# A change to a kernel

A Trainium2 kernel in raw Bass. Each change is traced through the code before it is run; then its result is given, and at the end why.

## The inputs

From the reference program:

~~~python
D_MODEL = 1024
BATCH = 1
SEQ = 1024
DEPTH = 1
DEC_BATCH = 8
DEC_SEQ = 16
PAST_LEN = 512
CHUNK = 64
MIX_W = D_MODEL // 2
N_BRANCH = 4
CONV_W = 4
EPS = 1e-6
S5_GROUP = 16
S5_GROUPS = MIX_W // S5_GROUP
S5_STATE = 64
GDN_HEADS = 4
GDN_DK = MIX_W // GDN_HEADS
GDN_DV = MIX_W // GDN_HEADS
LRU_BLOCKS = 8
LRU_BW = MIX_W // LRU_BLOCKS
LRU_C = 8.0
SSD_HEADS = 8
SSD_HEADDIM = MIX_W // SSD_HEADS
SSD_GROUPS = 2
SSD_STATE = 128
SSD_CONV_DIM = MIX_W + 2 * SSD_GROUPS * SSD_STATE
N_EXPERTS = 16
N_EXPERT_GROUPS = 4
EXPERTS_PER_GROUP = N_EXPERTS // N_EXPERT_GROUPS
TOP_K = 2
D_EXPERT = D_MODEL // 2
MOE_BLOCK = 128
IN_SPLITS = (MIX_W, 3 * MIX_W, MIX_W, GDN_HEADS, GDN_HEADS, MIX_W, MIX_W, MIX_W, SSD_CONV_DIM, SSD_HEADS, N_BRANCH * D_MODEL)
IN_COLS = sum(IN_SPLITS)
kernel_name = 'hybrid_streaming_encoder_step'
~~~

The reference program's inputs, by name, type and shape:

~~~text
x_prompt: float32 [1, 1024, 1024]
x_sample: float32 [8, 16, 1024]
c_prompt: float32 [1, 1024]
c_sample: float32 [8, 1024]
state_s5_re: float32 [1, 8, 32, 64]
state_s5_im: float32 [1, 8, 32, 64]
state_gdn: float32 [1, 8, 4, 128, 128]
cache_gdn_conv: float32 [1, 8, 3, 1536]
state_lru: float32 [1, 8, 512]
cache_lru_conv: float32 [1, 8, 3, 512]
state_ssd: float32 [1, 8, 8, 64, 128]
cache_ssd_conv: float32 [1, 8, 3, 1024]
norm_mix_w: float32 [1, 1024]
norm_moe_w: float32 [1, 1024]
norm_final_w: float32 [1024]
w_ada: float32 [1, 1024, 6144]
b_ada: float32 [1, 6144]
w_in: float32 [1, 1024, 9232]
s5_a_re: float32 [1, 32, 64]
s5_a_im: float32 [1, 32, 64]
s5_b_re: float32 [1, 32, 64, 16]
s5_b_im: float32 [1, 32, 64, 16]
s5_c_re: float32 [1, 32, 16, 64]
s5_c_im: float32 [1, 32, 16, 64]
s5_log_dt: float32 [1, 32]
s5_d: float32 [1, 512]
s5_w_glu: float32 [1, 512, 512]
gdn_conv_w: float32 [1, 4, 1536]
gdn_a_log: float32 [1, 4]
gdn_dt_bias: float32 [1, 4]
gdn_norm_w: float32 [1, 128]
lru_conv_w: float32 [1, 4, 512]
lru_conv_b: float32 [1, 512]
lru_w_a: float32 [1, 8, 64, 64]
lru_b_a: float32 [1, 512]
lru_w_x: float32 [1, 8, 64, 64]
lru_b_x: float32 [1, 512]
lru_lambda: float32 [1, 512]
ssd_conv_w: float32 [1, 4, 1024]
ssd_conv_b: float32 [1, 1024]
ssd_a_log: float32 [1, 8]
ssd_dt_bias: float32 [1, 8]
ssd_d: float32 [1, 8]
ssd_norm_w: float32 [1, 512]
w_branch: float32 [1, 4, 512, 1024]
w_out: float32 [1, 1024, 1024]
router_w: float32 [1024, 16]
router_bias: float32 [16]
moe_w_gate: float32 [1, 16, 1024, 512]
moe_w_up: float32 [1, 16, 1024, 512]
moe_w_down: float32 [1, 16, 512, 1024]
~~~

## The kernel

This version passes the check below. Parts that the changes do not touch are left out, as marked.

~~~python
import itertools
from contextlib import ExitStack
import numpy as np
import concourse.bass as bass
from concourse import mybir
F32 = mybir.dt.float32
ALU = mybir.AluOpType
ACT = mybir.ActivationFunctionType
AX = mybir.AxisListType
P = 128
D = 1024
KD = D // P
NP_TOK, NSEQ, SLEN = 1024, 8, 16
T = NP_TOK + NSEQ * SLEN
N3 = T // 3
NT = T // P
# ... lines 17 to 19 left out
NE = 16
BLK = 32
NGB = ((2 * T + NE * (BLK - 1)) // BLK + 3) // 4
# ... lines 23 to 30 left out
TWO_PI_LO = float(2 * np.pi - 6.28125)
ROUND = 12582912.0
# ... lines 33 to 35 left out
_cst("ident", P); _cst("ones", P); _cst("eps", 1)
CST_FIRST = 2 * P + 1
_cst("level", 7 * P)
_cst("neg_prompt", P); _cst("neg_sample", P); _cst("last", P); _cst("row", NSEQ); _cst("tri", 16)
_cst("token", NT); _cst("block", NB); _cst("before", NE)
# ... lines 41 to 44 left out
for _n, _w in (("norm_mix", 8), ("norm_moe", 8), ("norm_final", 8), ("b_ada", 48), ("s5_d", 16), ("gdn_conv", 48),
               ("gdn_norm", 1), ("lru_conv", 16), ("lru_conv_b", 4), ("lru_b_a", 4), ("lru_b_x", 4), ("lru_lambda", 4),
               ("ssd_conv", 32), ("ssd_conv_b", 8), ("ssd_d", 4), ("ssd_norm", 4), ("s5_re", 16), ("s5_im", 16),
               ("s5_dt", 16), ("alog", 1), ("dtb", 1), ("rbias", NE), ("lru_h0", 32), ("s5_x0r", 128), ("s5_x0i", 128)):
# ... lines 49 to 120 left out
    after, slots = {}, {}
# ... lines 122 to 124 left out
            after.setdefault(UNIT[slots[slot]], []).append(n)
        slots[slot] = (a, p, hs[-1])
    after[UNIT[("zb", 0, 1)]].append(LOOP_UNITS + 3)
    return after
VISITS_AFTER = visits_after()
SLICES = [(640, 512), (128, 512), (0, 128)]
CHUNK_AT = [t0 + P * c for t0, w in SLICES for c in range(w // P)]
# ... lines 132 to 138 stand in the diff
def slot_count(a, g):
    n = 0
    for x, y, s in LOADS:
        if s == SLOT[(a, g)]:
            n += 1
        if (x, y) == (a, g):
            return n
# ... lines 146 to 154 left out
        last = c == NT - 1
# ... lines 156 to 177 left out
        last = c == NT - 1
# ... lines 179 to 201 left out
def build(nc, A):
    with ExitStack() as ctx:
        def sb(name, shape):
            return ctx.enter_context(nc.sbuf_tensor(name, shape, F32))
        def sem(name):
            return ctx.enter_context(nc.semaphore(name))
# ... lines 208 to 224 left out
        arena = sb("arena", [P, ARENA])
        psum = ctx.enter_context(nc.psum_tensor("psum", [P, 8 * 512], F32))
        def cut(start, n):
            assert start + n <= ARENA
            return arena[:, start:start + n]
# ... lines 230 to 237 left out
        X = cut(R0, KD * T).rearrange("p (k t) -> p k t", k=KD)
        def bank(b, n=512, w=1):
            return psum[:, 512 * b:512 * b + n]
        def pset(s):
            return psum[:, 1536 * s:1536 * (s + 1)].rearrange("p (b c) -> p b c", b=3)[:, :, 0:N3]
        def tri3(ap):
            return ap.rearrange("p (b c) -> p b c", b=3)
        def c_(name, a=0, n=None):
            o, w = CST[name]
            return cst[:, o + a:o + a + (w if n is None else n)]
        def v_(name, a=0, n=1):
            return vec[:, VEC[name][0] + a:VEC[name][0] + a + n]
        ident, ones = c_("ident"), c_("ones")
# ... lines 251 to 260 left out
        s_dve = sem("s_dve"); s_act = sem("s_act")
# ... lines 262 to 286 left out
        m_route = sem("m_route"); m_turn = sem("m_turn")
# ... lines 288 to 301 left out
            def then(self, ins, s=None):
                s = self.own if s is None else s
                self.tell(ins, s)
                self.eng.wait_ge(s, self.n[s.name])
# ... lines 306 to 355 left out
        late_partial = [c_("level", NQ4 * j, NQ4) for j in range(3)]
# ... lines 357 to 408 left out
        E0 = 35328
        osq = [cut(31232 + 512 * i, 512) for i in range(2)]
        oacc = [cut(31232 + 512 * (2 + i), 512) for i in range(2)]
        ors, ort = cut(31232 + 512 * 4, 512), cut(31232 + 512 * 5, 512)
        olg = cut(31232 + 512 * 6, 512)
        res_tmp = cut(31232 + 512 * 7, P)
        assert 31232 + 512 * 7 + P <= MRG0
        G0 = E0 + 4 * T + P
# ... lines 417 to 423 stand in the diff
        posf, posi = hist[:, 20:38], hist[:, 40:58].bitcast(INT)
        idxi = hist[:, 60:60 + NGB].bitcast(INT)
        ecol = hist[0:16, 100:110]
        slot_h, slot_s, slot_r = [hist[:, 112 + 18 * i:130 + 18 * i] for i in range(3)]
        dstf = small[:, 72:72 + 2 * NGB].rearrange("p (a j) -> p a j", j=NGB)
        dsti = small[:, 72 + 2 * NGB:72 + 3 * NGB].bitcast(INT)
        erow = hist[0:1, 170:170 + 2 * NB].rearrange("p (a j) -> p a j", j=NB)
# ... lines 431 to 474 left out
        def hd(ap, h):
            return ap.rearrange("p (h t) -> p h t", h=h)
        def over(ap, n):
            return ap.unsqueeze(2).to_broadcast([ap.shape[0], ap.shape[1], n])
# ... lines 479 to 511 left out
        def dve_recip(V, name, m, rs, rt):
            freed(V.eng, name, m)
            V.then(nc.vector.reciprocal(rs, rt), s_recip)
# ... lines 515 to 544 left out
        def dve_conv(V, n, d, dst, wname, wt, ntile, bias=None):
# ... lines 546 to 786 left out
        def dve_residual(V, u, i, m):
            V.eng.wait_ge(o_fill, u + 1)
            t0, w = SLICES[i]
            ps, x = bank(u % 4), X[:, m, t0:t0 + w]
# ... lines 791 to 799 left out
            V.then(nc.vector.tensor_tensor(t, ps[:, w:].rearrange("p (b t) -> p b t", t=SLEN),
                                           over(g[:, 1:9], SLEN), ALU.mult))
# ... lines 802 to 810 left out
        def _(sp):
# ... lines 812 to 814 left out
            for i in range(4):
                sp.dma_start(X[:, 2 * i:2 * i + 2, :], A["xT"][:, 2 * i:2 * i + 2, :]).then_inc(s_x[i], 16)
# ... lines 817 to 928 left out
            for i, (t0, w) in enumerate(SLICES):
                sp.dma_start(X[:, :, t0:t0 + w], A["xT"][:, :, t0:t0 + w]).then_inc(s_x[i], 16)
# ... lines 931 to 999 left out
        def _(pe):
            pe.wait_ge(s_const, 16 * 3)
            pe.wait_ge(o_acc, KD)
            for c in range(NT):
                last = nc.tensor.matmul(bank(0)[:, c:c + 1], acc_a[:, P * c:P * (c + 1)], ones[:, 0:1], start=True, stop=True)
# ... lines 1005 to 1014 left out
            for n in range(3):
                for j in range(3):
                    c = 3 * n + j
                    last = nc.tensor.matmul(bank(3 + n)[:, P * j:P * (j + 1)], rs_a[:, c:c + 1].to_broadcast([P, P]), ident,
# ... lines 1019 to 1066 left out
            def spread(dst, r, t0):
                g = slice(r // 32 * 32, r // 32 * 32 + 32)
                return nc.tensor.matmul(dst, ident[g, r:r + 1].to_broadcast([32, P]), rows[g, t0:t0 + P], start=True, stop=True)
# ... lines 1070 to 1076 left out
            for c in range(NT):
# ... lines 1078 to 1091 left out
                nc.tensor.transpose(bank(2)[:, 0:96], rows[0:96, t0:t0 + P], ident[0:96, 0:96]).then_inc(c_bc, 1)
# ... lines 1093 to 1097 left out
                for h in range(GH):
                    nc.tensor.transpose(bank(5)[:, hs[h]], ck(4 + h), ident)
# ... lines 1100 to 1103 left out
                for h in range(GH):
                    last = nc.tensor.transpose(bank(2)[:, hs[h]], ck(8 + h), ident)
# ... lines 1106 to 1122 left out
                for lv, steps in enumerate(STEPS[c], 1):
# ... lines 1124 to 1151 left out
                    for f in range(2):
                        if lv > 1:
                            pe.wait_ge(c_x, 2 * at - 1 + f)
                        for e in range(2):
                            last = nc.tensor.transpose(bank(3 + f)[:, hs[e]], gXT[2 * f + e], ident)
# ... lines 1157 to 1167 left out
                    for i in range(steps):
# ... lines 1169 to 1178 left out
                        if lv == SOLVE - 1 and not sample and i == 0:
                            pe.wait_ge(c_lk, n + 2)
                            for f in range(2):
                                for e in range(2):
                                    last = nc.tensor.transpose(bank(3 + f)[:, hs[e]], cLK[SOLVE % 2][:, hs[2 * f + e]], ident)
# ... lines 1184 to 1216 left out
                else:
                    for a in hs:
                        nc.tensor.matmul(bank(5)[:, a], cPS[:, a], ident, start=True, stop=False)
# ... lines 1220 to 1239 left out
            for n, a, b, terms in ((0, 0, N3, (4,)), (1, N3, 2 * N3, (4,)), (2, 2 * N3, NP_TOK, (4,)), (2, NP_TOK, T, (4, 8))):
                for m in terms:
                    for h in range(GH):
                        last = nc.tensor.matmul(pset(s)[32 * h:32 * h + 32, n, a - n * N3:b - n * N3], ones[:, 0:32],
                                                QKV[:, m + h, a:b], start=(m == 4), stop=(m == terms[-1]))
            last.then_inc(s_fill[s], 1)
            def spread_roots(f):
# ... lines 1247 to 1249 left out
                for i in range(3):
                    h, n = root_place(f, i)
                    g = slice(32 * h, 32 * h + 32)
                    last = nc.tensor.matmul(pset(s)[:, i, :], ident[g, 32 * h:32 * h + 1].to_broadcast([32, P]),
# ... lines 1254 to 1272 left out
            for c in range(NT):
# ... lines 1274 to 1282 left out
                nc.tensor.transpose(bank(3)[:, 256:336], rows[0:80, t0:t0 + P], ident[0:80, 0:80])
                for g in range(2):
                    nc.tensor.matmul(bank(3)[:, g * P:(g + 1) * P], xk(4 + g), xk(6 + g), start=True, stop=True)
                for g in range(2):
                    nc.tensor.transpose(bank(4)[:, g * P:(g + 1) * P], xk(4 + g), ident)
                for m in range(KM):
                    last = nc.tensor.transpose(bank(5)[:, m * P:(m + 1) * P], xk(m), ident)
# ... lines 1290 to 1305 left out
                for h in range(SH):
                    q0, o0 = 64 * (h % 2), 2 * 512 + (h // 2) * P
                    y = psum[q0:q0 + 64, o0:o0 + P]
# ... lines 1309 to 1312 left out
                    else:
                        last = nc.tensor.matmul(y, dTMP[:, 64 * h:64 * h + 64], ident, start=False, stop=True)
# ... lines 1315 to 1336 left out
            for n in range(3):
                last = nc.tensor.matmul(pset(s)[:, n, :], ones, acc_s[:, n * N3:(n + 1) * N3], start=True, stop=True)
# ... lines 1339 to 1362 left out
            for i in range(4):
# ... lines 1364 to 1366 left out
                for k in range(16):
                    last = nc.tensor.transpose(psum[:, 1024 + k * P:1024 + (k + 1) * P], wb[:, k * P:(k + 1) * P], ident)
# ... lines 1369 to 1383 left out
                for q in range(4):
                    dst = psum[:, 256 * q:256 * (q + 1)]
# ... lines 1386 to 1433 left out
            def slice_norm(i):
# ... lines 1435 to 1438 left out
                nc.tensor.matmul(bank(0 if i == 2 else 4)[:, 0:w], ones, oacc[i % 2][:, 0:w], start=True, stop=True).then_inc(o_ss, 1)
# ... lines 1440 to 1448 left out
            def slice_scores(i):
                pe.wait_ge(o_lgc, i + 1)
                n, at = ((112, 128), (112, 0), (16, 256))[i]
                nc.tensor.transpose(bank(7)[:, at:at + n], olg[0:n, 0:P], ident[0:n, 0:n]).then_inc(m_r, 1)
            def half_rows(i, h):
# ... lines 1454 to 1457 left out
                for k in range(4):
                    last = nc.tensor.transpose(bank(5 + u % 2)[:, P * k:P * (k + 1)], HT[:, 4 * (h % 2) + k, t0:t0 + P], ident)
# ... lines 1460 to 1489 left out
            nc.tensor.transpose(bank(5)[0:72, 0:P], mod_g, ident).then_inc(m_turn, 1)
            def x_rows(v0, v1):
                for v in range(v0, v1):
                    c, u = v // 2, 2 * NT + 1 + v
                    pe.wait_ge(m_htok, u - 1)
                    for k in range(4):
                        last = nc.tensor.transpose(bank(5 + u % 2)[:, P * k:P * (k + 1)],
# ... lines 1497 to 1514 stand in the diff
                for q in range(NT * k, NT * (k + 1)):
                    o = 32 * (q % 4)
                    last = nc.tensor.matmul(bank(4)[o:o + NGB, 0:P], at_j[:, q, :], at_r[:, q, :], start=(q < 4), stop=(q >= 2 * NT - 4))
            last.then_inc(m_turn, 1)
            x_rows(13, 15)
            pe.wait_ge(m_route, ROUTE_IDS)
            nc.tensor.matmul(bank(4)[:, P:P + NGB], ids[0:96 + NGB], fold_j[0:96 + NGB], start=True, stop=True).then_inc(m_turn, 1)
            x_rows(15, 18)
            def turn_block(j):
# ... lines 1524 to 1526 left out
                for k in range(KD):
                    last = nc.tensor.transpose(bank(2 + k // 4)[:, P * (k % 4):P * (k % 4 + 1)],
                                               xg[j % 2][:, k * P:(k + 1) * P], ident)
# ... lines 1530 to 1545 left out
            for j in range(NST):
# ... lines 1547 to 1564 left out
                for k in range(2):
                    last = nc.tensor.transpose(bank(4)[:, k * P:(k + 1) * P], ehid[:, k * P:(k + 1) * P], ident)
# ... lines 1567 to 1578 left out
        def _(act):
# ... lines 1580 to 1585 left out
            for k in range(KD):
# ... lines 1587 to 1589 left out
                nc.scalar.activation(sq_a[k % 2] if k else acc_a, X[:, k, :], ACT.Square).then_inc(o_sq, 1)
            act.wait_ge(o_ss, 3)
            nc.scalar.activation(rt_a[:, 0:NT], bank(0)[:, 0:NT], ACT.Sqrt, bias=c_("eps"), scale=1.0 / D).then_inc(o_root, 3)
# ... lines 1593 to 1607 left out
            for m in range(13):
# ... lines 1609 to 1622 left out
                if m == 9:
                    act.wait_ge(n_rows, 5)
                    for n in range(3):
                        last = nc.scalar.activation(krt[:, n * N3:(n + 1) * N3], bank(7)[32 * n:32 * n + 32, 0:N3],
                                                    ACT.Sqrt, bias=c_("eps")[0:32])
                    last.then_inc(r_l, 1)
                if m == 5:
# ... lines 1630 to 1635 left out
                    nc.scalar.activation(rowt[1][0:16], rowt[1][0:16], ACT.Ln, bias=ones[0:16, 0:1]).then_inc(r_l, 1)
                    nc.scalar.activation(lam, lam, ACT.Ln, bias=ones[:, 0:1]).then_inc(k_act, 1)
# ... lines 1638 to 1734 left out
            for c in range(NT):
# ... lines 1736 to 1741 left out
                nc.scalar.activation(dEG, psum[:, 0:1024], ACT.Exp).then_inc(c_exp, 1)
# ... lines 1743 to 1758 left out
            act_root(S, "ssd_ss", 0, rt_s, 1.0 / MIX, c_("eps"))
# ... lines 1760 to 1818 left out
            for i in range(4):
                act.wait_ge(a_wt, i + 1)
                wb = WH[0]
                nc.scalar.activation(wb[:, 0:1024], psum[:, 1024:2048], ACT.Copy)
                nc.scalar.activation(wb[:, 1024:2048], psum[:, 2048:3072], ACT.Copy).then_inc(a_wc, 1)
# ... lines 1824 to 1827 left out
                for w, x0 in ((0, "s5_x0r"), (1, "s5_x0i")):
                    v = sV[w].rearrange("p (b q n) -> p b q n", b=2, q=2)
                    ps = psum[:, 1024 * (w + 1):1024 * (w + 2)].rearrange("p (b c) -> p b c", b=2)[:, :, 0:2 * NQ]
# ... lines 1831 to 1844 left out
                for k in range(4):
                    r = slice(32 * k, 32 * k + 32)
                    last = nc.scalar.activation(sDD[r, :, 3 - k:Q5, :],
                                                psum[r, 0:1024].rearrange("p (q l c) -> p q l c", q=4, c=32)[:, :, 0:5 + k, :],
# ... lines 1849 to 1875 left out
            def act_squares(i, m0, m1):
                for m in range(m0, m1):
# ... lines 1878 to 1890 left out
                    nc.scalar.activation(dst[:, 0:w], X[:, m, t0:t0 + w], ACT.Square).then_inc(o_sq, 1)
            def act_slice_root(i):
# ... lines 1893 to 1896 left out
                nc.scalar.activation(ort[:, 0:w], bank(0 if i == 2 else 4)[:, 0:w], ACT.Sqrt, bias=c_("eps"), scale=1.0 / D).then_inc(o_root, 1)
# ... lines 1898 to 1940 left out
            nc.scalar.activation(fss[:, 0:1], c_("eps"), ACT.Sigmoid)
# ... lines 1942 to 1946 left out
            nc.scalar.activation(scores[:, 16:144].rearrange("p (s j e) -> p s j e", s=2, j=4),
                                 bank(7)[:, 0:256].rearrange("p (s j e) -> p s j e", s=2, j=4)[:, :, :, 0:16], ACT.Sigmoid)
            nc.scalar.activation(scores[:, 0:16], bank(7)[:, 256:272], ACT.Sigmoid).then_inc(m_sc, 1)
# ... lines 1950 to 1953 left out
            act.wait_ge(m_turn, TURN_GATE)
            nc.scalar.activation(gate_t, bank(5)[0:72, 0:P], ACT.Copy).then_inc(m_htok, 1)
            for v in range(2 * NT):
                c, u = v // 2, 2 * NT + 1 + v
                act.wait_ge(m_ht, u)
                nc.scalar.activation(X[:, 4 * (v % 2):4 * (v % 2) + 4, c * P:(c + 1) * P], hd(bank(5 + u % 2), 4),
                                     ACT.Copy).then_inc(m_htok, 1)
            def act_turned(j):
# ... lines 1962 to 1964 left out
                nc.scalar.activation(xT[j % 2], psum[:, 1024:2048], ACT.Copy).then_inc(e_xc, 1)
# ... lines 1966 to 1989 left out
            nc.scalar.activation(small[:, 352:353], c_("eps"), ACT.Sqrt)
            store_block(act, NGB - 1)
            for s in range(NT + 2):
                if 1 <= s < NT + 1:
# ... lines 1994 to 1997 left out
                    nc.scalar.activation(fdg[i % 2], ident, ACT.Identity, scale=frs[:, i:i + 1]).then_inc(f_d, 1)
# ... lines 1999 to 2006 left out
                if s < NT:
                    act.wait_ge(f_f, s + 1)
                    S.then(nc.scalar.activation(yg[s][1], yg[s][0], ACT.Square, accum_out=fss[:, s:s + 1]))
                    nc.scalar.activation(frt[:, s:s + 1], fss[:, s:s + 1], ACT.Sqrt, bias=c_("eps"),
                                         scale=1.0 / D).then_inc(o_root, 1)
        @block.gpsimd
        def _(pool):
# ... lines 2014 to 2152 left out
            for j in range(NGB):
# ... lines 2154 to 2159 left out
                pool.indirect_dma_start(out=xg[j % 2], out_offset=None, in_=h_rows, in_offset=bass.IndirectOffsetOnAxis(
                    ap=idxi[:, j:j + 1], axis=0)).then_inc(e_x[j % 2], 16)
# ... lines 2162 to 2165 left out
            for s, c in enumerate(CHUNKS):
# ... lines 2167 to 2171 left out
                for k in range(2):
                    pool.indirect_dma_start(out=yg[s][k], out_offset=None, in_=y_raw if c == NT - 1 else y_rows,
                                            in_offset=bass.IndirectOffsetOnAxis(
                                                ap=posi[:, NT * k + c:NT * k + c + 1], axis=0)).then_inc(f_y[s % 4], 16)
        @block.vector
        def _(dve):
            V = Steps(dve, s_dve)
            tt, ts, stt = nc.vector.tensor_tensor, nc.vector.tensor_scalar, nc.vector.scalar_tensor_tensor
# ... lines 2180 to 2182 left out
            V.then(tt(fold, ident[:, 0:9], ident[:, 32:41], ALU.add))
            V.then(tt(fold, fold, ident[:, 64:73], ALU.add))
            V.then(tt(fold, fold, ident[:, 96:105], ALU.add))
# ... lines 2186 to 2193 left out
            V.then(nc.vector.reciprocal(rs_a[:, 0:NT], rt_a[:, 0:NT]), s_h)
            for n in range(3):
                a = slice(n * N3, (n + 1) * N3)
                dve.wait_ge(n_rows, n + 1)
                V.then(tt(HT[:, :, a], X[:, :, a], by(bank(3 + n)[:, 0:N3], KD), ALU.mult), n_xr)
            def dve_mod(dst, ps, m0, m1, s=None):
                V.then(tt(dst[:, m0:m1], ps.rearrange("p (m s) -> p m s", s=9), over(v_("b_ada", m0, m1 - m0), 9), ALU.add), s)
            def dve_amul(w, scale, nw, s=None):
                V.then(ts(amul3[:, w], mod3[:, scale:scale + 8, :], 1.0, None, ALU.add))
                V.then(tt(amul3[:, w], amul3[:, w], over(v_(nw, 0, 8), 9), ALU.mult), s)
# ... lines 2204 to 2207 left out
            for n in range(3):
# ... lines 2209 to 2211 left out
                for k in range(5):
                    h = HT[:, k, n * N3:min((n + 1) * N3, NP_TOK)]
                    last = ts(h, h, amul3[:, 0, k, 0:1], mod3[:, k, 0:1], ALU.mult, ALU.add)
# ... lines 2215 to 2222 left out
            for lv in (1, 4, 5):
                o = 2 if lv == 1 else 3 if lv == 4 else 6
                V.then(tt(c_("level", P * lv, P), c_("level", P * lv, P), c_("level", P * o, P), ALU.add))
            V.then(nc.vector.reduce_sum(half, c_("row").rearrange("p (j b) -> p b j", b=2), axis=AX.X))
            for m in range(12):
# ... lines 2228 to 2233 left out
                if m == 5:
# ... lines 2235 to 2238 left out
                    V.then(ts(rowt[0][0:16], rowt[0][0:16], v_("dtb")[0:16], None, ALU.add), s_zero)
                if m == 7:
# ... lines 2241 to 2243 left out
                    V.then(ts(rowt[1][0:16], rowt[1][0:16], nexpa, -1.0, ALU.mult, ALU.mult))
                    V.then(ts(lruc[:, 12:16], v_("lru_lambda", 0, 4), -1.0, 0.0, ALU.mult, ALU.max))
                    dve.wait_ge(k_act, 1)
                    V.then(tt(lruc[:, 12:16], lruc[:, 12:16], lruc[:, 8:12], ALU.add))
                    V.then(ts(lruc[:, 0:4], lruc[:, 12:16], 8.0, None, ALU.mult))
                    V.then(ts(lruc[:, 4:8], lruc[:, 12:16], -8.0, None, ALU.mult), k_dve)
# ... lines 2250 to 2255 left out
                if m == 10:
                    dve.wait_ge(r_l, 3)
                    V.then(nc.vector.reciprocal(rowt[0][0:16], krt[0:16]))
# ... lines 2259 to 2269 left out
            for c in range(NT):
# ... lines 2271 to 2274 left out
                V.then(tt(hd(cDT, 4), hd(bank(0), 4), over(colG[:, 0:4], P), ALU.subtract))
                V.then(tt(hd(cDT, 4), hd(cDT, 4), by(c_("neg_sample" if sample else "neg_prompt"), 4), ALU.add), c_diff)
# ... lines 2277 to 2284 left out
                if sample:
                    V.then(tt(hd(cUM[:, 0:512], 4), hd(cDT, 4), by(c_("last"), 4), ALU.mult))
                    V.then(nc.vector.reduce_sum(colK[:, 0:4], hd(cUM[:, 0:512], 4), axis=AX.X))
# ... lines 2288 to 2290 left out
                V.then(tt(hd(cKE, 4), hd(bank(5), 4), over(colK[:, 0:4], P), ALU.mult), c_ke)
                V.then(tt(hd(cVB, 4), hd(bank(2), 4), over(colV, P), ALU.mult))
                mask = SAMPLE_MASK if sample else STAGE_MASK
                masked = lambda lv: tt(hd(cLK[lv % 2], 4), hd(cLT, 4), by(c_("level", P * mask[lv], P), 4), ALU.mult)
# ... lines 2295 to 2301 left out
                V.then(tt(XTALL, ident.unsqueeze(1).unsqueeze(1).to_broadcast([P, 2, 2, P]),
                          cLK0.rearrange("p (f e t) -> p f e t", f=2, e=2), ALU.subtract), c_ops)
# ... lines 2304 to 2309 left out
                for lv, steps in enumerate(STEPS[c], 1):
                    if lv < len(STEPS[c]):
                        V.then(masked(lv + 1), c_lk)
                    if lv == SOLVE:
                        for f in range(2):
                            dve.wait_ge(c_p, 2 * (STAGE0[c] + lv - 1) + 1 + f)
                            tt(hd(cPS[:, 256 * f:256 * (f + 1)], 2), by(ident, 2), hd(bank(5 * f)[:, 0:256], 2),
                               ALU.subtract).then_inc(c_ps, 1)
# ... lines 2318 to 2323 left out
                    for i in range(steps):
                        for f in range(2):
                            dve.wait_ge(c_d, 2 * (STEP0[c][lv - 1] + i) + 1 + f)
                            y, z = [cXX[:, 512 * f + a:512 * f + a + 256] for a in (256, 0 if i < steps - 1 else 256)]
                            tt(z, y, bank(1 + f)[:, 0:256], ALU.subtract).then_inc(c_x, 1)
# ... lines 2329 to 2338 left out
                else:
                    wait_load(dve, "gdn_state", 0)
                    dve.wait_ge(c_us, c + 1)
                    for h in range(GH):
                        V.then(tt(hd(cUM[:, 256 * (h % 2):256 * (h % 2 + 1)], 2), by(cU[:, h * P:(h + 1) * P], 2), over(half, P),
# ... lines 2344 to 2348 left out
                        new = hd(psum[:, 0:2048], 4)[:, :, 256 * (h % 2):256 * (h % 2 + 1)].rearrange("p j (b v) -> p j b v", b=2)
# ... lines 2350 to 2372 left out
            for c in range(NT):
# ... lines 2374 to 2377 left out
                V.then(tt(hd(dDT, 8), hd(psum[:, 0:1024], 8), over(colG[:, 4:12], P), ALU.subtract))
                V.then(tt(hd(dDT, 8), hd(dDT, 8), by(c_("neg_sample" if sample else "neg_prompt"), 8), ALU.add), c_diff)
                V.then(nc.vector.tensor_copy(dB, bank(4)[:, 0:256]))
                V.then(tt(hd(dXD, 8), hd(bank(5), 8), over(colG[:, 36:44], 64), ALU.mult))
                dve.wait_ge(c_exp, NT + c + 1)
                if sample:
                    for g in range(2):
                        V.then(tt(hd(dTMP, 4), hd(dDT[:, 512 * g:512 * (g + 1)], 4), by(c_("last"), 4), ALU.mult))
                        V.then(nc.vector.reduce_sum(colK[:, 4 * g:4 * g + 4], hd(dTMP, 4), axis=AX.X))
# ... lines 2387 to 2391 left out
                V.then(tt(hd(dXW, 8), hd(bank(5), 8), over(colW, 64), ALU.mult))
                if sample:
                    dve.wait_ge(c_tok, NT + 1)
                    V.then(tt(hd(dTMP, 8), hd(bank(0), 8), over(colE[:, 0:SH], 64), ALU.mult))
# ... lines 2396 to 2406 left out
                if not sample:
                    dve.wait_ge(d_s, c + 1)
                    V.then(tt(hd(dH, 8), hd(dH, 8), over(colL[:, 0:8], 64), ALU.mult))
# ... lines 2410 to 2416 left out
                else:
# ... lines 2418 to 2420 left out
                    for b in range(2):
                        V.then(ts(dBM, dB, half[:, b:b + 1], None, ALU.mult), c_um)
                        for j in range(4):
                            V.then(tt(H0[:, 2 * j + b], H0[:, 2 * j + b], over(hd(colL, 8)[:, :, 2 * j + b], 64), ALU.mult))
# ... lines 2425 to 2437 left out
            def reduce_angle(dst, shift):
                V.then(ts(s5("t1"), s5("th"), shift, None, ALU.add))
                V.then(ts(s5("t0"), s5("t1"), float(1 / (2 * np.pi)), ROUND, ALU.mult, ALU.add))
                V.then(ts(s5("t0"), s5("t0"), ROUND, None, ALU.subtract))
                V.then(stt(out=s5("t1"), in0=s5("t0"), scalar=-TWO_PI_HI, in1=s5("t1"), op0=ALU.mult, op1=ALU.add))
                V.then(stt(out=s5("t1"), in0=s5("t0"), scalar=-TWO_PI_LO, in1=s5("t1"), op0=ALU.mult, op1=ALU.add))
                V.then(ts(dst, s5("t1"), 3.141592, -3.141592, ALU.min, ALU.max))
            reduce_angle(s5("sin"), 0.0)
            reduce_angle(s5("cos"), float(np.pi / 2))
# ... lines 2447 to 2458 left out
            V.then(nc.vector.reciprocal(s5("den"), s5("den")))
            V.then(ts(s5("t0"), s5("lre"), -1.0, None, ALU.add))
# ... lines 2461 to 2466 left out
            V.then(tt(s5("fim"), s5("fim"), s5("t1"), ALU.subtract))
# ... lines 2468 to 2470 left out
            for k in range(9):
                V.then(tt(s5("t0"), s5("pi", k), s5("pi", k), ALU.mult))
                V.then(tt(s5("pr", k + 1), s5("pr", k), s5("pr", k), ALU.mult))
                V.then(tt(s5("pr", k + 1), s5("pr", k + 1), s5("t0"), ALU.subtract))
                V.then(tt(s5("t0"), s5("pr", k), s5("pi", k), ALU.mult))
                V.then(ts(s5("pi", k + 1), s5("t0"), 2.0, None, ALU.mult))
# ... lines 2477 to 2485 left out
            for n in (1, 2, 4):
                lo, hi = slice(1, n + 1), slice(n + 1, 2 * n + 1)
                ar, ai = pw[:, 0, :, lo], pw[:, 1, :, lo]
                br, bi = over(pw[:, 0, :, n], n), over(pw[:, 1, :, n], n)
# ... lines 2490 to 2492 left out
                V.then(tt(pw[:, 0, :, hi], pw[:, 0, :, hi], tmp, ALU.subtract))
# ... lines 2494 to 2526 left out
            V.then(tt(t[0], br, over(s5("fre"), 32), ALU.mult))
            V.then(tt(t[1], bi, over(s5("fim"), 32), ALU.mult))
            V.then(tt(t[2], bi, over(s5("fre"), 32), ALU.mult))
            V.then(tt(t[3], br, over(s5("fim"), 32), ALU.mult))
            V.then(tt(br, t[0], t[1], ALU.subtract))
# ... lines 2532 to 2537 left out
            def dve_masks():
# ... lines 2539 to 2543 left out
                V.then(nc.vector.tensor_copy(hd(sID4, 4), by(ident[0:32, 0:32], 4)))
            def dve_matrices(i):
# ... lines 2546 to 2548 left out
                V.then(tt(wb[:, 0], wb[:, 0], tb, ALU.subtract))
# ... lines 2550 to 2562 left out
                tt(hd(sDIAG, 4), hd(sID4, 4), over(v_("s5_d", 4 * i, 4)[0:32], 32), ALU.mult)
# ... lines 2564 to 2567 left out
                V.then(tt(ca[:, 0], ca[:, 0], tc, ALU.subtract))
                V.then(tt(tc, lags(cr, i, Q5 + 1), powers(1, i, Q5 + 1), ALU.mult))
                V.then(tt(ca[:, 1], lags(ci, i, Q5 + 1), powers(0, i, Q5 + 1), ALU.mult))
                V.then(stt(out=ca[:, 1], in0=ca[:, 1], scalar=-1.0, in1=tc, op0=ALU.mult, op1=ALU.subtract), a_ca)
            def dve_rotation(i):
# ... lines 2573 to 2575 left out
                for k in range(7):
                    n = 1 << k
                    pr, pi = [over(s5(x, k + 3)[:, 4 * i:4 * i + 4], n) for x in ("pr", "pi")]
# ... lines 2579 to 2582 left out
                    tt(c4[:, :, n:2 * n], c4[:, :, n:2 * n], t4[0][:, :, 0:n], ALU.subtract)
# ... lines 2584 to 2587 left out
                V.then(tt(hd(sR, 4), by(sMASK, 4), over(s5("mag")[:, 4 * i:4 * i + 4], NQ), ALU.mult))
# ... lines 2589 to 2591 left out
            for i in range(4):
# ... lines 2593 to 2598 left out
                V.then(tt(sZ[1], sT2[0], sT2[1], ALU.subtract))
# ... lines 2600 to 2603 left out
                V.then(tt(sV[0], sT2[0], sT2[1], ALU.subtract))
# ... lines 2605 to 2607 left out
                lr, li = [over(pw[:, w, 4 * i:4 * i + 4, Q5], 9) for w in range(2)]
# ... lines 2609 to 2612 left out
                V.then(tt(fr, sLAST[2], sLAST[3], ALU.subtract))
# ... lines 2614 to 2627 left out
            def dve_slice_root(i):
                t0, w = SLICES[i]
                dve.wait_ge(o_root, i + 4)
                V.then(nc.vector.reciprocal(ors[:, 0:w], ort[:, 0:w]), o_rs)
            def dve_slice_scale(i, k0, k1):
                t0, w = SLICES[i]
                w = w if i else NP_TOK - t0
                for k in range(k0, k1):
                    stt(out=HT[:, k, t0:t0 + w], in0=X[:, k, t0:t0 + w], scalar=amul3[:, 1, k, 0:1], in1=ors[:, 0:w],
                        op0=ALU.mult, op1=ALU.mult).then_inc(o_mul, 1)
            tt(fold_j, ident[:, 0:NGB], ident[:, 32:32 + NGB], ALU.add)
            V.then(tt(hist[:, 552:552 + NGB], ident[:, 64:64 + NGB], ident[:, 96:96 + NGB], ALU.add))
            V.then(tt(fold_j, fold_j, hist[:, 552:552 + NGB], ALU.add))
            V.then(nc.vector.tensor_copy(mod_g.rearrange("p (s k) -> p k s", s=9), mod3[:, 40:48, :]))
            for i in range(3):
# ... lines 2643 to 2651 left out
                for m in range(KD):
# ... lines 2653 to 2655 left out
                    if i == 1 and m == 1:
                        dve_slice_root(0)
                        w0 = NP_TOK - SLICES[0][0]
                        xs, hs = X[:, :, NP_TOK:T], HT[:, :, NP_TOK:T]
                        hq = hs.rearrange("p k (b t) -> p k b t", t=SLEN)
                        V.then(tt(hs, xs, by(ors[:, w0:512], KD), ALU.mult))
                        V.then(tt(hq, hq, amul3[:, 1, :, 1:9].unsqueeze(3).to_broadcast([P, KD, NSEQ, SLEN]), ALU.mult))
                        V.then(tt(hq, hq, mod3[:, 24:32, 1:9].unsqueeze(3).to_broadcast([P, KD, NSEQ, SLEN]), ALU.add))
                        dve_slice_scale(0, 0, KD)
                    if i == 2 and m == 1:
                        dve_slice_root(1)
                    if i == 2 and 2 <= m < 6:
                        dve_slice_scale(1, 2 * (m - 2), 2 * (m - 1))
# ... lines 2669 to 2675 stand in the diff
                s4 = src.rearrange("p (n j) -> p n j", j=4)
                si, sj = s4.unsqueeze(2).to_broadcast([P, n, 4, 4]), s4.unsqueeze(3).to_broadcast([P, n, 4, 4])
                ca = cmpA[:, 0:16 * n].rearrange("p (n j i) -> p n j i", j=4, i=4)
                cb_ = cmpB[:, 0:16 * n].rearrange("p (n j i) -> p n j i", j=4, i=4)
                V.then(tt(ca, si, sj, ALU.is_gt))
                V.then(tt(cb_, si, sj, ALU.is_equal))
                V.then(tt(cmpB[:, 0:16 * n].rearrange("p (n x) -> p n x", x=16),
                          cmpB[:, 0:16 * n].rearrange("p (n x) -> p n x", x=16), by(c_("tri"), n), ALU.mult))
                V.then(tt(cmpA[:, 0:16 * n], cmpA[:, 0:16 * n], cmpB[:, 0:16 * n], ALU.add))
                V.then(nc.vector.reduce_sum(dst.rearrange("p (n j) -> p n j", j=4), ca, axis=AX.X))
            ranks(rank, rsel, 36)
            V.then(ts(picked, rank, 1.5, None, ALU.is_lt))
            V.then(tt(rtmp, picked, rsel, ALU.mult))
            V.then(nc.vector.reduce_sum(grp[:, 0:36], hd(rtmp, 36), axis=AX.X))
            ranks(grp[:, 36:72], grp[:, 0:36], 9)
            V.then(ts(grp[:, 36:72], grp[:, 36:72], 0.5, None, ALU.is_lt))
            V.then(tt(hd(picked, 36), hd(picked, 36), over(grp[:, 36:72], 4), ALU.mult), m_route)
            V.then(ts(first1, rank, 0.5, None, ALU.is_lt))
            V.then(tt(first1, first1, picked, ALU.mult))
            def pick_both(dst, src):
                V.then(tt(rtmp, src, first1, ALU.mult))
                V.then(nc.vector.reduce_sum(dst[:, 0, :], hd(rtmp, 9), axis=AX.X))
# ... lines 2698 to 2722 stand in the diff
            V.then(ts(slot_h, slot_h, ROUND, None, ALU.subtract))
            V.then(ts(slot_s, slot_h, NGB - 0.5, None, ALU.is_gt))
            V.then(stt(out=slot_r, in0=slot_h, scalar=-64.0, in1=posf, op0=ALU.mult, op1=ALU.add))
            V.then(stt(out=slot_r, in0=slot_s, scalar=64.0, in1=slot_r, op0=ALU.mult, op1=ALU.add))
            V.then(stt(out=slot_h, in0=slot_s, scalar=-float(NGB), in1=slot_h, op0=ALU.mult, op1=ALU.add))
            V.then(tt(at_j, by(c_("block", 0, NGB), 2 * NT), over(slot_h, NGB), ALU.is_equal))
            a4 = at_j.rearrange("p (k c) j -> p k c j", k=2)
            V.then(tt(a4[:, 0], a4[:, 0], over(c_("token"), NGB), ALU.mult))
            V.then(ts(rtmp[:, 0:NT], c_("token"), 2048.0, None, ALU.add))
            V.then(tt(a4[:, 1], a4[:, 1], over(rtmp[:, 0:NT], NGB), ALU.mult), m_route)
            V.then(stt(out=posf, in0=slot_h, scalar=float(P), in1=slot_r, op0=ALU.mult, op1=ALU.add))
            V.then(ts(slot_s, slot_r, 64.0, None, ALU.subtract))
            for k in range(2):
# ... lines 2736 to 2741 stand in the diff
            V.then(tt(erow[:, 1, 1:NB], erow[:, 0, 1:NB], erow[:, 0, 0:NB - 1], ALU.not_equal))
            V.then(nc.vector.tensor_copy(eint[:, 1, 1:NB], erow[:, 1, 1:NB]))
            dve.wait_ge(m_turn, TURN_IDT)
            V.then(ts(dstf[:, 0, :], bank(4)[:, P:P + NGB], 2047.5, -2048.0, ALU.is_ge, ALU.mult))
            V.then(tt(idxi, dstf[:, 0, :], bank(4)[:, P:P + NGB], ALU.add), m_route)
            for k in range(2):
                V.then(ts(posf[:, NT * k + NC7:NT * k + NT], c_("token", 0, 1), float(P * k), None, ALU.add))
            V.then(nc.vector.tensor_copy(posi, posf), m_route)
            V.then(nc.vector.tensor_copy(dstf[:, 1, :], idxi))
            V.then(stt(out=dstf[:, 0, :], in0=dstf[:, 0, :], scalar=-float(P) / 2048.0, in1=dstf[:, 1, :], op0=ALU.mult, op1=ALU.add))
            V.then(ts(dstf[:, 1, :], dstf[:, 1, :], NP_TOK - 0.5, float(1 << 20), ALU.is_lt, ALU.mult))
            V.then(stt(out=dstf[:, 0, :], in0=dstf[:, 0, :], scalar=-float(NP_TOK), in1=dstf[:, 1, :], op0=ALU.add, op1=ALU.add))
# ... lines 2754 to 2777 left out
            for s in range(NT + 2):
                if s < NT:
                    c = CHUNKS[s]
                    y0, y1 = yg[s]
                    xc = X[:, :, c * P:(c + 1) * P]
# ... lines 2783 to 2785 left out
                    else:
                        V.then(ts(y0, y0, w12[:, 0, c:c + 1], None, ALU.mult))
                if 1 <= s < NT + 1:
                    i = s - 1
                    dve.wait_ge(o_root, UP_ROOT + i + 1)
                    V.then(nc.vector.reciprocal(frs[:, i:i + 1], frt[:, i:i + 1]), o_rs)
# ... lines 2792 to 2798 left out
                if s >= 2:
                    i = s - 2
                    dve.wait_ge(f_t, i + 1)
                    tt(hd(yg[i][1][:, 0:512], 4), hd(bank(2 * (i % 4)), 4), over(v_("norm_final", 0, 4), P),
# ... lines 2803 to 2806 left out
def _constants():
# ... lines 2808 to 2812 left out
    put("ident", np.eye(P))
    put("ones", 1.0)
    put("level", np.concatenate([(s >> (k + 1) == t >> (k + 1)) & ((s >> k) & 1 == 0) & ((t >> k) & 1 == 1)
                                 for k in range(7)], axis=1))
    put("neg_prompt", np.where(t >= s, 0.0, -1e30))
# ... lines 2818 to 2823 left out
    put("before", s < np.arange(NE)[None, :])
# ... lines 2825 to 2832 left out
def kernel(**inputs):
# ... lines 2834 to 2867 left out
    put("rbias", np.broadcast_to(i["router_bias"], (P, NE)))
# ... lines 2869 to 2872 left out
    h = np.concatenate([i["cache_gdn_conv"][0], i["cache_ssd_conv"][0], i["cache_lru_conv"][0]], axis=2)
# ... lines 2874 to 2881 left out
    nar = np.concatenate([w[:, o["ab"]:o["ab"] + 4], w[:, o["dt"]:o["dt"] + 8], w[:, o["bb"]:o["bb"] + 4]], axis=1)
# ... lines 2883 to 2888 left out
    arr["moe"] = np.concatenate([i[n][0].reshape(NE, -1, P, wd).transpose(0, 2, 1, 3).reshape(NE, P, 4096)
                                 for n, wd in (("moe_w_gate", 512), ("moe_w_up", 512), ("moe_w_down", 1024))], axis=2)
# ... lines 2891 to 2914 left out
    for name, shape in (("h_rows", (T, D)), ("y_rows", (NB * BLK, D)), ("slot_token", (NB * BLK, 1))):
# ... lines 2916 to 2932 left out
~~~

## The check

Each version is built for the chip and then run in the instruction-level simulator with its race detector on. The run must end, and the outputs must be finite and agree with the reference within bounds. A version can fail by a data race, a semaphore race, a deadlock, NaN or inf, wrong values, a read of memory that it has not written, or a refusal by the build. The simulator fills memory that was never written with NaN and refuses most reads of bytes that still belong to an earlier tile. The race detector takes semaphore waits and drains, with what follows from them, as order. Queue order serves between TensorE's matmuls and transposes, except in the row-tile case below; on another engine it does not order a compute instruction's write after an earlier compute instruction's read, whatever the distance. It also counts as data races, when nothing orders them, two engines on one PSUM bank and 32-partition quadrant, reads included; two matmuls from different row tiles of one tiling mode into one bank and quadrant; and two Pool instructions in which different Q7 cores both read or both write the same 16 partitions, the cores being counted from each operand's start partition. A wait on an engine's compute instruction covers its earlier compute instructions. Most reads of SBUF or PSUM bytes last written under another tensor's name are refused, padding included.

## Change 1, to the kernel above

~~~diff
--- before.py
+++ after.py
@@ -132,7 +132,7 @@
 HALF0 = [0, 8, 16]
 ADA = 12
 ROUTE_MASK, ROUTE_NBLK, ROUTE_POS, ROUTE_E0, ROUTE_OJ, ROUTE_IDS, ROUTE_IDX, ROUTE_TAB, ROUTE_DST = range(1, 10)
-TURN_GATE, TURN_MASKT, TURN_START, TURN_POST, TURN_IDS, TURN_IDT = range(1, 7)
+TURN_GATE, TURN_RANK, TURN_COUNT, TURN_START, TURN_POST, TURN_IDS, TURN_IDT = range(1, 8)
 ADA_EARLY = 4
 LATE = ADA - ADA_EARLY
 SLOT = {(a, g): s for a, g, s in LOADS}
@@ -417,7 +417,8 @@
         scores, rsel, rank, picked, weight, first1, rtmp = [cut(G0 + 144 * i, 144) for i in range(7)]
         grp = cut(G0 + 144 * 7, 36 * 4)
         cmpA, cmpB = rows[:, 0:576], rows[:, 576:1152]
-        ones_row, mask_row, cum_row = cut(E0, T), cut(E0 + 2 * T, T), cut(E0 + 3 * T, T)
+        within, new_expert, tot_to, rank_at = c_("level", 0, P), c_("level", 128, 144), c_("level", 272, 144), c_("level", 416, 144)
+        nblk, nblk_to = c_("level", 560, NE), c_("level", 576, NE)
         htok = [cut(17408, D), cut(18432, D)]
         INT = mybir.dt.int32
         w12 = hist[:, 0:18].rearrange("p (k c) -> p k c", k=2)
@@ -1497,18 +1498,21 @@
                                                    X[:, 4 * (v % 2) + k, c * P:(c + 1) * P], ident)
                     last.then_inc(m_ht, 1)
             pe.wait_ge(m_route, ROUTE_MASK)
+            by_expert = picked.rearrange("p (c e) -> p e c", e=NE)
+            nc.tensor.matmul(bank(1)[:, 0:144].rearrange("p (e c) -> p e c", e=NE), ones, by_expert, start=True, stop=True)
+            nc.tensor.matmul(bank(0)[:, 0:144].rearrange("p (e c) -> p e c", e=NE), within, by_expert,
+                             start=True, stop=True).then_inc(m_turn, 1)
             for c in range(NT):
-                last = nc.tensor.transpose(psum[0:16, P * c:P * (c + 1)], picked[:, 16 * c:16 * c + 16], ident)
+                last = nc.tensor.matmul(bank(7)[0:16, 201:202], picked[:, 16 * c:16 * c + 16], ones[:, 0:1], start=(c == 0), stop=(c == NT - 1))
             last.then_inc(m_turn, 1)
-            x_rows(0, 7)
+            x_rows(0, 1)
             pe.wait_ge(m_route, ROUTE_NBLK)
             nc.tensor.matmul(bank(7)[0:16, 200:201], c_("before")[0:16], ecol[:, 1:2], start=True, stop=True).then_inc(m_turn, 1)
+            x_rows(1, 2)
             pe.wait_ge(m_route, ROUTE_POS)
-            for c in range(NT):
-                nc.tensor.transpose(bank(7)[:, 16 * c:16 * c + 16], cum_row[0:16, c * P:(c + 1) * P], ident[0:16, 0:16])
             nc.tensor.matmul(bank(7)[0:1, 256:256 + NB], ones[0:16, 0:1], cmpB[0:16, 0:NB],
                              start=True, stop=True).then_inc(m_turn, 1)
-            x_rows(7, 13)
+            x_rows(2, 13)
             pe.wait_ge(m_route, ROUTE_OJ)
             for k in range(2):
                 pe.wait_ge(m_or, k + 1)
@@ -2669,7 +2673,9 @@
                 square(KD - 1)
             dve_slice_root(2)
             dve_slice_scale(2, 0, KD)
-            V.then(nc.vector.memset(ones_row[0:16], 1.0))
+            V.then(ts(within, c_("neg_prompt"), -0.5, None, ALU.is_ge))
+            V.then(nc.vector.memset(new_expert, 1.0))
+            V.then(nc.vector.memset(new_expert[:, 0:144:NT], 0.0))
             dve.wait_ge(m_sc, 1)
             V.then(tt(hd(rsel, 9), hd(scores, 9), by(v_("rbias", 0, NE), 9), ALU.add))
             def ranks(dst, src, n):
@@ -2698,25 +2704,27 @@
                 V.then(tt(rsel, src, picked, ALU.mult))
                 V.then(tt(rsel, rsel, rtmp, ALU.subtract))
                 V.then(nc.vector.reduce_sum(dst[:, 1, :], hd(rsel, 9), axis=AX.X))
-            dve.wait_ge(m_turn, TURN_MASKT)
-            V.then(nc.vector.tensor_copy(mask_row[0:16], psum[0:16, 0:T]))
-            V.then(nc.vector.tensor_tensor_scan(cum_row[0:16], ones_row[0:16], mask_row[0:16], 0.0, ALU.mult, ALU.add))
-            V.then(ts(ecol[:, 0:1], cum_row[0:16, T - 1:T], 1.0 / BLK, (BLK - 1.0) / BLK - 0.498, ALU.mult, ALU.add))
+            dve.wait_ge(m_turn, TURN_RANK)
+            V.then(nc.vector.tensor_tensor_scan(tot_to, new_expert, bank(1)[:, 0:144], 0.0, ALU.mult, ALU.add))
+            dve.wait_ge(m_turn, TURN_COUNT)
+            V.then(ts(ecol[:, 0:1], bank(7)[0:16, 201:202], 1.0 / BLK, (BLK - 1.0) / BLK - 0.498, ALU.mult, ALU.add))
             V.then(ts(ecol[:, 0:1], ecol[:, 0:1], ROUND, None, ALU.add))
             V.then(ts(ecol[:, 1:2], ecol[:, 0:1], ROUND, None, ALU.subtract), m_route)
+            V.then(tt(rank_at, tot_to, bank(1)[:, 0:144], ALU.subtract))
             dve.wait_ge(m_turn, TURN_START)
             V.then(tt(ecol[:, 2:3], bank(7)[0:16, 200:201], ecol[:, 1:2], ALU.add))
-            V.then(ts(ecol[:, 3:4], bank(7)[0:16, 200:201], float(BLK), -1.0, ALU.mult, ALU.add))
-            V.then(ts(cum_row[0:16], cum_row[0:16], ecol[:, 3:4], None, ALU.add))
             V.then(ts(cmpB[0:16, 0:NB], c_("block", 0, NB)[0:16], ecol[:, 2:3], None, ALU.is_ge), m_route)
-            V.then(tt(weight, scores, picked, ALU.mult))
-            V.then(nc.vector.reduce_sum(grp[:, 72:81], hd(weight, 9), axis=AX.X))
-            V.then(nc.vector.reciprocal(grp[:, 72:81], grp[:, 72:81]))
-            V.then(tt(hd(weight, 9), hd(weight, 9), over(grp[:, 72:81], NE), ALU.mult))
+            V.then(ts(nblk, hd(tot_to, NE)[:, :, NT - 1], 1.0 / BLK, (BLK - 1.0) / BLK - 0.498, ALU.mult, ALU.add))
+            V.then(ts(nblk, nblk, ROUND, None, ALU.add))
             dve.wait_ge(m_turn, TURN_POST)
-            V.then(nc.vector.tensor_copy(cmpA[:, 0:144], bank(7)[:, 0:144]))
             V.then(ts(erow[:, 0, :], bank(7)[0:1, 256:256 + NB], NE - 1.0, None, ALU.min))
             V.then(nc.vector.tensor_copy(eint[:, 0, :], erow[:, 0, :]), m_route)
+            V.then(ts(nblk, nblk, ROUND, None, ALU.subtract))
+            V.then(nc.vector.tensor_tensor_scan(nblk_to, ones[:, 0:NE], nblk, 0.0, ALU.mult, ALU.add))
+            V.then(tt(nblk_to, nblk_to, nblk, ALU.subtract))
+            V.then(ts(nblk_to, nblk_to, float(BLK), -1.0, ALU.mult, ALU.add))
+            V.then(tt(rank_at, rank_at, bank(0)[:, 0:144], ALU.add))
+            V.then(tt(cmpA[:, 0:144].rearrange("p (c e) -> p e c", e=NE), hd(rank_at, NE), over(nblk_to, NT), ALU.add))
             pick_both(posf.rearrange("p (k c) -> p k c", k=2), cmpA[:, 0:144])
             V.then(ts(slot_h, posf, 1.0 / 64, 0.5 / 64 - 0.5, ALU.mult, ALU.add))
             V.then(ts(slot_h, slot_h, ROUND, None, ALU.add))
@@ -2736,6 +2744,10 @@
                 h = slice(NT * k, NT * (k + 1))
                 tt(at_r[:, h, 0:64], by(c_("block", 0, 64), NT), over(slot_r[:, h], 64), ALU.is_equal)
                 V.then(tt(at_r[:, h, 64:P], by(c_("block", 0, 64), NT), over(slot_s[:, h], 64), ALU.is_equal), m_or)
+            V.then(tt(weight, scores, picked, ALU.mult))
+            V.then(nc.vector.reduce_sum(grp[:, 72:81], hd(weight, 9), axis=AX.X))
+            V.then(nc.vector.reciprocal(grp[:, 72:81], grp[:, 72:81]))
+            V.then(tt(hd(weight, 9), hd(weight, 9), over(grp[:, 72:81], NE), ALU.mult))
             pick_both(w12, weight)
             dve.wait_ge(m_turn, TURN_IDS)
             V.then(nc.vector.tensor_copy(ids[0:96 + NGB], bank(4)[0:96 + NGB, 0:P]), m_route)
~~~

### Trace

1. Hunks in order.
 - Constants: `TURN_MASKT` gives way to `TURN_RANK, TURN_COUNT`; the `TURN_` names now run from 1 to 7.
 - Buffers: `ones_row`, `mask_row` and `cum_row` go. `within`, `new_expert`, `tot_to`, `rank_at`, `nblk` and `nblk_to` are cut from `c_("level")`.
 - PE: nine transposes into banks 0 to 2 become one matmul into bank 1, one into bank 0, and nine N=1 matmuls into bank 7 column 201. The nine `cum_row` transposes go. `x_rows` is split at 1, 2 and 13.
 - DVE setup: `within` and `new_expert` are filled.
 - DVE routing: scans and per-expert offsets replace the row scan; the `weight` block leaves this place.
 - DVE later: the `weight` block reappears after the `at_r` writes.

2. Does each wait on `m_turn` meet its own increment? PE increments in program order: `mod_g` transpose 1, bank 0 matmul 2, last column-201 matmul 3, `before` matmul 4, block-row matmul 5, `at_j` matmul 6, `ids` matmul 7. The names give GATE 1, RANK 2, COUNT 3, START 4, POST 5, IDS 6, IDT 7. All increments come from one engine, whose matmuls complete in program order, as the Trainium skill's TensorE page states. The counts agree.

3. Does `m_route` keep its numbering? DVE adds: `picked` 1, `ecol[:, 1:2]` 2, `cmpB` 3, `eint[:, 0, :]` 4, `a4[:, 1]` 5, `ids` 6, `idxi` 7, `posi` 8. These fit MASK, NBLK, POS, E0, OJ, IDS, IDX and TAB. None was added or removed.

4. Can the handshake cycle? PE waits MASK, issues 2 and 3, runs `x_rows(0, 1)`, then waits NBLK. DVE needs only 2 and 3 to reach NBLK. PE then issues 4, runs `x_rows(1, 2)` and waits POS, for which DVE needs 4. POST needs POS; OJ needs POST. `x_rows` waits `m_htok`, fed by ACT from `m_ht`, and ACT's copies wait on nothing from DVE routing in the printed lines. The ranges 0-1, 1-2, 2-13, 13-15 and 15-18 cover 18 trips once each. No cycle appears.

5. Who owns `level` when it is overwritten? It is 7*128 = 896 wide; the new pieces end at 576+16 = 592. Slices are 0:128, 128:272, 272:416, 416:560, 560:576 and 576:592, which do not overlap. The level masks serve the delta solve, and `masked` reads them on DVE. `late_partial` also lies there; its uses are left out. Its uses likely end before these slices are written. All new pieces keep the tensor name `cst`. Printed lines show no later reader of the masks.

6. Are the new buffers written before use? `within` = (`neg_prompt` >= -0.5), giving 1 where t >= s and 0 elsewhere. `new_expert` is set to 1, then columns 0, 9, ..., 135 to 0, sixteen columns. Each goes through `V.then`, which waits on its own increment, and PE reads `within` after `ROUTE_MASK`, a later DVE instruction. `tot_to`, `rank_at`, `nblk` and `nblk_to` are each written whole by DVE before they are read. The stepped slice is ordinary indexing.

7. Are the matmuls right? Bank 1: `ones` transposed times `picked` viewed (e c) gives, on every partition, the count for expert e in chunk c at column 9e+c. Bank 0: out[t] = sum over s <= t, the inclusive rank inside the chunk. Both outputs are 144 fp32 columns, inside one 512-column bank, both `start=True`. The column-201 chain: c=0 starts, c=8 stops, M=16, N=1, giving the total per expert on partitions 0-15. No other group opens in bank 7 between them, so the bit clearing described on the Trainium skill's PSUM page harms nothing; the `before` matmul later clears bits, not data.

8. Do the scans compute the old numbers? State = `new_expert`*state + bank 1: at column 9e it restarts, so `tot_to` at 9e+c is the sum over chunks 0..c. Subtracting bank 1 leaves the exclusive sum. Adding bank 0 gives the inclusive rank over all tokens, as the old row scan did. `nblk` reads column 9e+8, the total, and applies the same scale, offset and ROUND pair as `ecol`; rounding occurs between separate instructions. For a total of 33: 1.03125+0.96875-0.498 = 1.502, rounded 2, correct. For 32: 1.47, rounded 1. For 0: 0.47, rounded 0. The exclusive `nblk_to`, times 32 minus 1, matches the removed `ecol[:, 3:4]`. The output view (c e) -> e c places expert e, chunk c at 16c+e, the old column layout that `pick_both` expects.

9. Are the operands legal? Each scan or `tt` takes at most one PSUM tensor: bank 1 with `new_expert`, bank 1 with `tot_to`, bank 0 with `rank_at`. All start at partition 0. Outputs are SBUF fp32. `over(nblk_to, NT)` is [P,16,9], equal to `hd(rank_at, NE)`.

10. Can engines meet in one PSUM bank? Banks 0 and 1 are now written on all quadrants instead of partitions 0-15. Their former users are residual tiles read by DVE, and ACT's root on bank 0 for slice 2; DVE waits `o_root` in `dve_slice_root(2)` before `picked`, so MASK covers both. While DVE reads bank 1, PE writes bank 7, then banks 5 and 6. When DVE reads bank 0 after POST, PE is in `x_rows` or waiting OJ, and OJ follows that read. Expert blocks use gathered rows, after `idxi`.

11. Bank 7: ACT's sigmoids read it before `m_sc`, which DVE awaits before MASK. DVE reads column 201 after COUNT; the next PE write there awaits NBLK, signalled after the read. Column 200 is read after START; the next write awaits POS, signalled after that. The K=128 chain and the K=16 matmul into bank 7 are thus separated by waits, and both start at partition 0, so these two are no row-tile pair.

12. Does SBUF order hold around removed lines? `cmpA` columns 0:144 are now written directly; `cmpB` starts at 576, so PE's read of `cmpB` is untouched. `picked` is read by PE and not rewritten in the printed lines. The cum-row transposes took no `m_turn` of their own, so dropping them removes no order another reader used.

13. Is the moved `weight` block still fed? `scores` and `picked` must survive the `at_j` and `at_r` writes. Those placements are in lines left out. `weight`, `picked`, `first1` and `rsel` are adjacent cuts that the following `pick_both(w12, weight)` uses in that same place in the passing order; for `scores` and `grp` the printed lines show no overlap. `rsel` is rewritten by `pick_both` in sequence, and `w12` comes after the division as it did.

14. Weighing: no count, layout, bank or handshake is off. The riskiest new access is the write of `within` over `level`, closed by the mask readers lying earlier on DVE; the left-out uses of `late_partial` and the placement of `at_r` leave some doubt. The forecast is that the version passes.

Verdict before the run: it passes the check (chance of passing: 82 in 100).

### Result

The version passed the check. It also gave the right result on a Trainium2 chip.

## Why change 1 passed

A near version failed with a data race:

~~~text
RaceCondition: Single-core race (core 0)
WRITE(arena) without proper synchronization with prior op READ(arena) which is DVE instruction #1874, but this WRITE is only synchronized with DVE instructions through #1868. The current op is SDMA packets on HWDGE queue of SP (qSPDynamicHW) engines 0,1,2,3,4,5,6,7,8,9,10,11,12,13,14,15 (#278 on engine 0).
Prior Instruction I-28611 : DVE TensorTensor wait:S[s_dve]>=813 out=[dt.float32@rows_set:[[1152, 128], [1, 16], [16, 9]]] in=[dt.float32@arena_set+35616:[[46080, 128], [1, 144]], dt.float32@arena_set+35776:[[46080, 128], [1, 16], [0, 9]]] op=AluOpType.add  update:S[s_dve]++1
[cut]
~~~

From that version to this one:

~~~diff
--- before.py
+++ after.py
@@ -418,6 +418,6 @@
         grp = cut(G0 + 144 * 7, 36 * 4)
         cmpA, cmpB = rows[:, 0:576], rows[:, 576:1152]
-        within, new_expert, tot_to, rank_at = c_("level", 0, P), cut(E0, 144), cut(E0 + 144, 144), cut(E0 + 288, 144)
-        nblk, nblk_to = cut(E0 + 432, NE), cut(E0 + 448, NE)
+        within, new_expert, tot_to, rank_at = c_("level", 0, P), c_("level", 128, 144), c_("level", 272, 144), c_("level", 416, 144)
+        nblk, nblk_to = c_("level", 560, NE), c_("level", 576, NE)
         htok = [cut(17408, D), cut(18432, D)]
         INT = mybir.dt.int32
~~~

The easiest place to break was where the rank scratch lives. This change moves work behind the block-to-expert signal: after `V.then(nc.vector.tensor_copy(eint[:, 0, :], erow[:, 0, :]), m_route)`, the fourth `m_route` increment, DVE still reads `nblk`, `nblk_to` and `rank_at`, ending in the add into `cmpA`.

The near version kept them at `E0`. Its message names a DVE add reading arena 35616, which is `E0 + 288` (`rank_at`), and 35776, `E0 + 448` (`nblk_to`), raced by an SP DMA write to the arena. Counting back from DVE #1874 through the printed instructions, #1868 is that `eint` copy. So SP very likely waits on `ROUTE_E0` and then loads over `E0`; its wait is among the left-out lines.

Here `c_("level", 416, 144)` and `c_("level", 576, NE)` put the scratch in `cst`, which that arena write cannot touch. The rule, from the check: a DMA's write needs a semaphore path from another engine's earlier reads, and a wait on an engine's compute instruction covers, of that engine's compute instructions, only that one and earlier ones.

In the kernel before the change, `cum_row` also lay in the arena above `E0`, at `E0 + 3 * T`, but its last readers were the PE transposes before `TURN_POST`, which DVE awaited before the `eint` copy.

The trace in hindsight. Steps 5 and 6 decided it: the scratch lies inside the 896 columns of `level`, in disjoint slices, each written before its first read. The trace never asked why the scratch is not at `E0`, nor what may be loaded there after the `eint` copy, so the risk shown by the near version was avoided without being named.

Step 13 is false in "adjacent cuts": in the list `rsel` is index 1, `rank` 2, `picked` 3, so `rank` lies between them. Step 14 gives a wrong reason in "closed by the mask readers lying earlier on DVE": the check does not count DVE queue order for a write after an earlier read, and the waits that `V.then` issues between them are what order it.

Step 5 rested on a guess about `late_partial`, step 13 on the unprinted places of `at_j` and `at_r`. The passing run settles both for the simulator, and the right result on the chip shows no harm there.

To carry over. When work is moved behind a semaphore increment that releases a region to a DMA, check that every buffer this work still reads lies outside that region, or that the increment follows the last read.
